# A change to a kernel

A Trainium2 kernel in raw Bass. Each change is traced through the code before it is run; then its result is given, and at the end why.

## The inputs

From the reference program:

~~~python
D_MODEL = 1024
BATCH = 1
SEQ = 512
DEPTH = 1
D_PLE = 256
HEAD_DIM = 64
ROPE_DIM = HEAD_DIM // 4
ROPE_THETA = 500000.0
N_HEADS_A = 8
N_HEADS_B = 8
WIDTH_A = N_HEADS_A * HEAD_DIM
WIDTH_B = N_HEADS_B * HEAD_DIM
N_IDX_HEADS = 8
IDX_DIM = 64
TOPK_MAX = 256
Q_BLOCK = 128
EPS = 1e-6
NEG = -1e30
SPLITS = (WIDTH_A, HEAD_DIM, HEAD_DIM, WIDTH_A,
          N_IDX_HEADS * IDX_DIM, IDX_DIM, N_IDX_HEADS,
          WIDTH_B, WIDTH_B, WIDTH_B, N_HEADS_B, WIDTH_B)
D_IN = sum(SPLITS)
ROPE_THETA_2 = 10000.0
BLOCK = 128
SWA_HEADS = 8
SWA_KV_HEADS = 2
SWA_GROUP = SWA_HEADS // SWA_KV_HEADS
WINDOW = 128
MLA_HEADS = 8
MLA_NOPE_DIM = 64
MLA_ROPE_DIM = 32
MLA_V_DIM = 64
MLA_QK_DIM = MLA_NOPE_DIM + MLA_ROPE_DIM
Q_LORA_RANK = 384
KV_LORA_RANK = 256
D_FF = -(-8 * D_MODEL // (3 * 256)) * 256
IN_WIDTH = int(sum(IN_SIZES))
IN_OFFSETS = [int(v) for v in np.cumsum(IN_SIZES)[:-1]]
_drawn_inputs = setup_inputs
def setup_inputs(seed=0):
    out = dict(first_inputs(seed))
    for name, value in second_inputs(seed + 1).items():
        if name != "x":
            out[name + "_2"] = value
    return out
def setup_inputs(seed=0):
    import zlib
    import numpy as np
    out = dict(_drawn_inputs(seed))
    spreads = {}
    factors = {'g_post': 4.427,
     'g_ple': 4.707,
     'mix_norm_g_2': 8.0,
     'swa_sinks_2': 182.463,
     'q_norm_g_2': 8.0,
     'kv_norm_g_2': 8.0,
     'ffn_norm_g_2': 5.708,
     'final_norm_g_2': 23.931}
    for name, (base, spread) in spreads.items():
        noise = np.random.default_rng([zlib.crc32(name.encode()), seed]).standard_normal(out[name].shape)
        drawn = base * np.exp(spread * noise) if base else spread * noise
        out[name] = __import__('jax').numpy.asarray(drawn.astype(out[name].dtype))
    for name, factor in factors.items():
        out[name] = (out[name] * factor).astype(out[name].dtype)
    return out
~~~

## The kernel

This version passes the check below. Parts that the changes do not touch are left out, as marked.

~~~python
from contextlib import ExitStack
import numpy as np
import concourse.bass as bass
from concourse import mybir
F32 = mybir.dt.float32
F32R = mybir.dt.float32r
BF16 = mybir.dt.bfloat16
ALU = mybir.AluOpType
ACT = mybir.ActivationFunctionType
P = 128
S = 512
NB = S // P
D = 1024
KD = D // P
DH = 64
# ... lines 16 to 22 left out
QR, KVR, MR = 384, 256, 32
MQK = DH + MR
# ... lines 25 to 28 left out
O2_Q, O2_KV, O2_QL, O2_KVL, O2_GA, O2_GB = 0, 512, 768, 1152, 1440, 2464
# ... lines 30 to 56 left out
    for n, half, freqs in (
        ("1", 8, f(500000.0) ** (-np.arange(8, dtype=f) / f(8))),
        ("2", 32, f(10000.0) ** (-np.arange(0, 64, 2, dtype=f) / f(64))),
        ("3", 16, f(10000.0) ** (-np.arange(0, 32, 2, dtype=f) / f(32))),
    ):
# ... lines 62 to 65 left out
def plan_weights():
    chunks, units = [], {}
    def unit(name, rows, per, pieces):
        first, n = len(chunks), sum(w for _, _, w in pieces)
        sizes = per if isinstance(per, list) else [per] * (rows // P // per)
        k = 0
        for size in sizes:
            off, ps = 0, []
            for arr, col, w in pieces:
                ps.append((arr, k * P, col, w, off))
                off += w
            assert size * n <= CH
            chunks.append((size, n, ps, k))
            k += size
        units[name] = (first, len(sizes), rows // P, n)
    w1, w2 = "w_in", "w_in_2"
# ... lines 82 to 91 left out
    for n, arr in (("ya", "w_branch_a"), ("yb", "w_branch_b")):
# ... lines 93 to 100 left out
    for i in range(2):
        unit(f"pg{i}", D, 4, [("w_ple_gate", 512 * i, 512)])
    unit("sq", D, 4, [(w2, O2_Q, 512)])
    unit("skv", D, 8, [(w2, O2_KV, 256)])
# ... lines 105 to 117 stand in the diff
        unit(f"f{i}", D, 4, [("w_gate_2", 256 * i, 256), ("w_up_2", 256 * i, 256)])
    unit("down", DFF, 2, [("w_down_2", 0, D)])
    return chunks, units
CHUNKS, UNITS = plan_weights()
# ... lines 122 to 132 left out
def band_keys(b):
    return max(b - 1, 0), b + 1
# ... lines 135 to 154 stand in the diff
RING = 5
LAG_R, LAG_T, LAG_HI, LAG_LO, LAG_PV = 2, 4, 4, 5, 8
def plan_banks():
    count = [0] * 8
    use = {}
    def fill(stage, banks):
        use[stage] = []
        for b in banks:
# ... lines 163 to 192 stand in the diff
    fill("norm3", [6, 7])
    fill("sq", four); fill("norm4", [6, 7]); fill("skv", four)
    fill("ql", four); fill("kvl", four)
# ... lines 196 to 206 stand in the diff
        fill(f"f{i}", four)
    fill("xr", list(range(8))); fill("down", list(range(8)))
    return use
USE = plan_banks()
def build(nc, dram, out):
    ctx = ExitStack()
    with ctx:
        def sb(name, shape, dt=F32):
            return ctx.enter_context(nc.sbuf_tensor(name, shape, dt))
        def sem(name):
            return ctx.enter_context(nc.semaphore(name))
        def place(name, offset, shape, dt=F32):
            with ExitStack() as st:
                if offset:
                    st.enter_context(nc.sbuf_tensor("below_" + name, [P, int(offset * 256)], F32))
                return st.enter_context(nc.sbuf_tensor(name, shape, dt))
# ... lines 223 to 241 left out
        aH = sb("aH", [P, KD, S], F32R)
        aL = sb("aL", [P, KD, S], F32R)
        rB = sb("rB", [P, S])
        ssum = sb("ssum", [P, S])
        sq = sb("sq", [P, 2, S])
# ... lines 247 to 270 left out
        gA, gB = place("gA", 115, [P, NB, S]), place("gB", 32, [P, NB, S])
        sgM = [place("sgM0", 123, [P, NB, S]), place("sgM1", 0, [P, NB, S])]
        spA = place("spA", 44, [P, NB, H, P], F32R)
        sg, tmp = place("sg", 16, [P, 2, S]), place("tmp", 20, [P, 2, S])
        pH, pL = place("pH", 24, [P, 2, S], F32R), place("pL", 28, [P, 2, S], F32R)
        pr = place("pr", 32, [P, 2, S])
        uH, uL = place("uH", 40, [P, KD, S], F32R), place("uL", 56, [P, KD, S], F32R)
        yA, yB = place("yA", 72, [P, KD, S]), place("yB", 88, [P, KD, S])
# ... lines 279 to 291 left out
        kvl = place("kvl", 88, [P, NB, KVR + MR])
        ckH, ckL = place("ckH", 20, [P, 2, S], F32R), place("ckL", 24, [P, 2, S], F32R)
        mk = [place(f"mk{i}", 6 * i, [P, NB, 4, MQK]) for i in range(2)]
        uq = [place(f"uq{i}", 92.5 - 80.5 * i, [P, NB, QR]) for i in range(2)]
        mvS = place("mvS", 44, [P, 2, NB, H, DH], F32R)
# ... lines 297 to 303 stand in the diff
        fH, fL = place("fH", 16, [P, NF, S], F32R), place("fL", 60, [P, NF, S], F32R)
        fg, fu = place("fg", 104, [P, 2, S]), place("fu", 108, [P, 2, S])
        gfin = place("gfin", 104, [P, D])
        xr = xT[:, :, :].rearrange("p a b -> p (a b)").rearrange("p (b d) -> p b d", b=NB)
        oT, eT = yB, yA
# ... lines 309 to 331 left out
        u_mul, u_hi_ready, u_lo_ready = sem("u_mul"), sem("u_hi_ready"), sem("u_lo_ready")
# ... lines 333 to 339 left out
        sg_ready, z_ready = sem("sg_ready"), sem("z_ready")
# ... lines 341 to 357 left out
        def wait_filled(eng, stage, i):
            b, n = USE[stage][i]
            eng.wait_ge(filled[b], n + 1)
        def wait_emptied(eng, stage, i):
            b, n = USE[stage][i]
            eng.wait_ge(emptied[b], n + 1)
        def bank_of(stage, i):
            return bank[USE[stage][i][0]]
        def empties(ins, stage, i):
            ins.then_inc(emptied[USE[stage][i][0]], 1)
# ... lines 368 to 395 left out
        block = ctx.enter_context(nc.Block())
        @block.sync
        def _(sp_):
            sp_.dma_start(gv[:], dram["gains"]).then_inc(gains_landed, 16)
            xv = dram["xT"].rearrange("(k p) t -> p k t", p=P)
            def load(c):
# ... lines 402 to 406 left out
                for arr, r0, c0, w, off in ps:
                    src = dram[arr][0, r0:r0 + per * P, c0:c0 + w].rearrange("(k p) n -> p k n", p=P)
# ... lines 409 to 426 left out
            for c in range(2, len(CHUNKS)):
# ... lines 428 to 445 left out
                if c == UNITS["wo0"][0] + 1:
                    sp_.wait_ge(u_lo_ready, 16)
                    sp_.dma_start(xT[:], xv).then_inc(x_back, 16)
                if c == UNITS["m2"][0]:
                    sp_.wait_ge(u_lo_ready, 8)
                    sp_.dma_start(pr[:], dram["pT"].rearrange("(k p) t -> p k t", p=P)).then_inc(p_landed, 16)
# ... lines 452 to 458 stand in the diff
                    sp_.wait_ge(ff_lo, NF)
                    sp_.dma_start(gfin[:], dram["final_norm_g_2"].broadcast_to([P, D])).then_inc(small_landed, 16)
# ... lines 461 to 465 left out
        def _(pool):
            pool.memset(ones[:], 1.0).then_inc(ones_ready, 1)
            next_chunk = [0]
            def lo_through(c_end):
                for c in range(next_chunk[0], min(c_end + 1, len(CHUNKS))):
                    n = CHUNKS[c][0] * CHUNKS[c][1]
                    pool.wait_ge(w_hi_ready, c + 1)
                    pool.tensor_tensor(out=w_lo[:, c % 2, 0:n], in0=w_raw[:, c % 2, 0:n],
                                       in1=w_hi[:, c % 2, 0:n].bitcast(F32), op=ALU.subtract).then_inc(w_lo_ready, 1)
                    next_chunk[0] = c + 1
# ... lines 476 to 481 left out
            def lo_quarter(c, q):
                n = CHUNKS[c][0] * CHUNKS[c][1] // 4
                at = slice(q * n, q * n + n)
                if q == 0:
                    pool.wait_ge(w_hi_ready, c + 1)
                ins = pool.tensor_tensor(out=w_lo[:, c % 2, at], in0=w_raw[:, c % 2, at],
# ... lines 488 to 491 left out
            def scale_rows(name, sc_):
                a = ATT[name]
                for i in range(NU):
                    h, b = a.units[i]
                    n = (a.keys(b)[1] - a.keys(b)[0]) * P
                    pool.wait_ge(row_inv, a.index * NU + i + 1)
                    s = sc_[:, i % RING, 0:n]
# ... lines 499 to 505 stand in the diff
                        pool.wait_ge(scaled, a.index * NU + i + 1)
                        split_head(h + 2)
            def split_pair(j):
                for p, t in enumerate((qbT, kbT)):
                    pool.wait_ge(pair_hi_ready, 2 * j + p + 1)
                    pool.tensor_tensor(out=pair_lo(p, j), in0=t[:, j, :], in1=pair_hi(p, j).bitcast(F32),
                                       op=ALU.subtract).then_inc(pair_lo_ready, 1)
            def split_head(h):
                for p, (t, m_) in enumerate(((mqT, mQ), (mkT, mK))):
                    pool.wait_ge(mla_hi_ready, 2 * h + p + 1)
                    pool.tensor_tensor(out=m_[0:MQK, h % 2, 1, :], in0=t[0:MQK, h, :],
                                       in1=m_[0:MQK, h % 2, 0, :].bitcast(F32), op=ALU.subtract).then_inc(mla_lo_ready, 1)
                pool.wait_ge(mla_lo_ready, 2 * h + 2)
# ... lines 519 to 521 left out
            lo_through(UNITS["ga"][0] + 1)
# ... lines 523 to 531 stand in the diff
            lo_through(len(CHUNKS) - 1)
        @block.scalar
        def _(act):
            nxt = [0]
            def hi_through(c_end):
                for c in range(nxt[0], min(c_end + 1, len(CHUNKS))):
                    n = CHUNKS[c][0] * CHUNKS[c][1]
                    act.wait_ge(w_landed[c % 2], landed[c])
                    if c >= 2:
                        wait_used(act, c - 2)
                    act.activation(w_hi[:, c % 2, 0:n], w_raw[:, c % 2, 0:n], ACT.Copy).then_inc(w_hi_ready, 1)
                    nxt[0] = c + 1
            def ahead(unit):
                first, n, _, _ = UNITS[unit]
                hi_through(first + n)
            def evac(stage, i, dst, src=None, scale=1.0):
                wait_filled(act, stage, i)
                src = bank_of(stage, i)[:] if src is None else src
                empties(act.activation(dst, src, ACT.Copy, scale=scale), stage, i)
            def square(n, j, src):
                base = 8 * (n - 1)
# ... lines 553 to 559 left out
            def hi_half(c, q):
                n = CHUNKS[c][0] * CHUNKS[c][1] // 2
                at = slice(q * n, q * n + n)
# ... lines 563 to 569 left out
            def silu(g, j):
# ... lines 571 to 576 stand in the diff
                for i in range(NU + LAG_PV + 1):
                    if i > LAG_PV and (i - LAG_PV) % NB == 0:
                        h = (i - LAG_PV) // NB - 1
# ... lines 580 to 582 left out
                    if LAG_HI <= i < NU + LAG_HI:
# ... lines 584 to 587 left out
                        act.activation(p_views(a, u, pt, 0), t_view(a, u), ACT.Copy).then_inc(p_hi, 1)
                    if 0 <= i < NU:
# ... lines 590 to 592 left out
                        act.wait_ge(biased, a.index * NU + i + 1)
                        act.activation(s, s, ACT.Exp, bias=nbias[:, i:i + 1], scale=scale,
                                       accum_out=sums[:, i:i + 1]).then_inc(exped, 1)
# ... lines 596 to 607 stand in the diff
                for b in range(NB):
                    act.activation(st[:, b, :, 0:DH], tm_[:, b, :].rearrange("p (h d) -> p h d", h=H),
                                   ACT.Copy).then_inc(split_hi, 1)
            def twice_high(dst, src):
                for c in range(2):
                    act.activation(dst[:, :, c * DH:(c + 1) * DH], src, ACT.Copy).then_inc(split_hi, 1)
# ... lines 614 to 659 left out
            exps("fox", sp, pT, attB)
# ... lines 661 to 665 left out
            for j in range(H):
                evac("t.qa", j, qaS[:, j, :])
            hi_through(UNITS["m0"][0] + 1)
            exps("dsa", sp, pT, attA)
# ... lines 670 to 687 stand in the diff
                        act.activation(sg[:, j % 2, :], sg[:, j % 2, :], ACT.Sigmoid).then_inc(sg_ready, 1)
                        if n >= 2:
                            t = 4 * (n - 2) + j
                            if t >= 1:
                                hi_z(t - 1, y, zH, base)
                hi_z(7, y, zH, base)
# ... lines 694 to 700 stand in the diff
            for n in range(2):
                ahead(f"wo{n}")
# ... lines 703 to 769 left out
            for stage, tiles, dst, g, base in (("t.cq", 3, cqH, "q", 0), ("t.ck", 2, ckH, "kv", 3)):
                for j in range(tiles):
# ... lines 772 to 778 stand in the diff
                ahead(f"uq{i}")
                for b in range(NB):
                    evac(f"uq{i}", b, uq[i][:, b, :], src=bank_of(f"uq{i}", b)[:, 0:QR])
                ahead(f"ukv{i}")
                for b in range(NB):
                    src = bank_of(f"ukv{i}", b)[:].rearrange("p (h d) -> p h d", h=4)
# ... lines 785 to 798 stand in the diff
                wait_emptied(act, f"wp{j // 4}", j % 4)
                act.activation(aH[:, j, :], xT[:, j, :], ACT.Copy, scale=gv[:, GV["ffn"] + j:GV["ffn"] + j + 1]).then_inc(a_hi_ready, 1)
# ... lines 801 to 824 left out
        def _(dve):
            steps, ropes = [0], [0]
            def link(ins):
                steps[0] += 1
                ins.then_inc(dve_step, 1)
                dve.wait_ge(dve_step, steps[0])
            def mult(o, a, b):
                return dve.tensor_tensor(out=o, in0=a, in1=b, op=ALU.mult)
            def add_sq(n, j):
                base = 8 * (n - 1)
# ... lines 835 to 874 left out
            def evac(stage, i, dst, src=None):
                wait_filled(dve, stage, i)
                empties(dve.tensor_copy(dst, bank_of(stage, i)[:] if src is None else src), stage, i)
            def softmax(name, sc_, pt, k_bias):
                a = ATT[name]
                scale = MQK ** -0.5 if name == "mla" else DH ** -0.5
                for i in range(NU + LAG_LO):
# ... lines 882 to 899 left out
                    if 0 <= i < NU:
# ... lines 901 to 904 left out
                        else:
                            dve.tensor_scalar(nbias[:, i:i + 1], mx[:, i:i + 1], -scale, None,
                                              ALU.mult).then_inc(biased, 1)
                    if i >= LAG_LO:
                        u = i - LAG_LO
                        dve.wait_ge(p_hi, a.index * NU + u + 1)
# ... lines 911 to 913 left out
                    if name == "fox" and i in PAIR_HI_AT:
# ... lines 915 to 923 stand in the diff
            def split_pair(j):
# ... lines 925 to 929 left out
            def split_head(h):
                if h >= 2:
                    wait_filled(dve, "mla.l", NB * (h - 1) - 1)
                for t, m_ in ((mqT, mQ), (mkT, mK)):
                    dve.tensor_copy(m_[0:MQK, h % 2, 0, :], t[0:MQK, h, :]).then_inc(mla_hi_ready, 1)
            splits = [0]
            def split_low(tm_, st):
                for b in range(NB):
                    splits[0] += 1
                    dve.wait_ge(split_hi, splits[0])
                    dve.tensor_tensor(out=st[:, b, :, DH:P], in0=tm_[:, b, :].rearrange("p (h d) -> p h d", h=H),
                                      in1=st[:, b, :, 0:DH].bitcast(F32), op=ALU.subtract).then_inc(split_lo, 1)
            def twice_low(dst, hi, src):
                splits[0] += 2
                dve.wait_ge(split_hi, splits[0])
# ... lines 945 to 957 stand in the diff
                    link(mult(y[1][:, t, :], sg[:, q % 2, :], y[1][:, t, :]))
                    dve.tensor_tensor(out=y[0][:, t, :], in0=y[0][:, t, :], in1=y[1][:, t, :],
                                      op=ALU.add).then_inc(z_ready, 1)
                def low(t):
                    dve.wait_ge(u_hi_ready, 2 * base + 8 + t + 1)
# ... lines 963 to 969 stand in the diff
                    if 1 <= q <= 16:
                        prod(q - 1)
                    if q >= 10:
                        low(q - 10)
# ... lines 974 to 1024 left out
            for b in range(1, NB):
                lo, hi = span[b]
                ins = dve.tensor_tensor(out=sc[:, hi - P:hi], in0=sc[:, hi - P:hi], in1=tab("causal")[:, 3 * P:4 * P],
# ... lines 1028 to 1066 left out
                    lambda h, b: tab("causal")[:, 3 * P:4 * P] if b == 0 else sc[:, span[b][0]:span[b][1]])
            dve.wait_ge(*att_done("fox"))
# ... lines 1069 to 1075 stand in the diff
                        dve.wait_ge(u_lo_ready, i - 1)
                    dve.wait_ge(gate_ready, i + 1)
                    mult(tmp[:, i % 2, :], att[:, i % 4, :], g[:, i % 4, :]).then_inc(u_mul, 1)
                if i >= 1:
# ... lines 1080 to 1086 stand in the diff
                                  op=ALU.subtract).then_inc(p_lo_ready, 1)
            def residual(n, gname, after, gnext):
# ... lines 1089 to 1151 left out
            dve.wait_ge(*att_done("swa"))
            wait_emptied(dve, "swa.t", NU - 1)
            for i in range(2):
                for b in range(NB):
# ... lines 1156 to 1190 stand in the diff
                    wait_filled(dve, f"wp{j // 4}", j % 4)
                    empties(dve.tensor_tensor(out=xT[:, j, :], in0=bank_of(f"wp{j // 4}", j % 4)[:], in1=xT[:, j, :],
# ... lines 1193 to 1219 left out
            for step in range(NB + 1):
                if step < NB:
                    for half in range(2):
# ... lines 1223 to 1226 left out
                        ins = dve.tensor_tensor(out=part, in0=bank_of("down", i)[:], in1=part, op=ALU.add)
# ... lines 1228 to 1235 left out
        def _(pe):
# ... lines 1237 to 1243 left out
            def gemm(unit, in_hi, in_lo, token_major, in_ready=None, between=None, k_first=0, by_rows=False):
                first, n_chunks, _, _ = UNITS[unit]
                for c in range(first, first + n_chunks):
                    if c != first + n_chunks - 1 or by_rows:
                        for k in range(CHUNKS[c][0]):
                            if between and CHUNKS[c][3] + k == UNITS[unit][2] - 1:
                                between()
                            for j in range(4):
                                part(unit, c, j, in_hi, in_lo, token_major, in_ready, k_first, k, k + 1)
                    else:
                        for j in range(4):
                            part(unit, c, j, in_hi, in_lo, token_major, in_ready, k_first, 0, CHUNKS[c][0])
            def part(unit, c, j, in_hi, in_lo, token_major, in_ready, k_first, k0, k1):
                first, n_chunks, total, n = UNITS[unit]
# ... lines 1258 to 1263 left out
                wh, wl = w_view(w_hi, c), w_view(w_lo, c)
                for k in range(k0, k1):
                    kk = CHUNKS[c][3] + k
                    if in_ready and j == 0:
                        in_ready(kk)
                    ah, al = in_hi[:, k_first + kk, :], in_lo[:, k_first + kk, :]
                    if token_major:
                        tok = slice(j * P, (j + 1) * P)
                        o = out_b[:, 0:n]
                        pairs = ((ah[:, tok], wh[:, k, :]), (ah[:, tok], wl[:, k, :]), (al[:, tok], wh[:, k, :]))
                    else:
# ... lines 1275 to 1299 left out
            def side(name, at, to):
                units = SIDE[name]
                steps = [(u, *s) for u, groups in zip(units, (((0, 1), (2, 3)), (range(NB),))) for s in side_steps(u, groups)]
                for u, c, j, k in steps[at:to]:
# ... lines 1304 to 1311 stand in the diff
                        k0, k1 = a.keys(b)
                        if b == 0 and name == "fox":
# ... lines 1314 to 1319 left out
                            ins = pe.matmul(o, q, k, start=(m == 0), stop=(m == len(pairs) - 1))
                        if name == "fox":
# ... lines 1322 to 1329 stand in the diff
                        k0, k1 = a.keys(b)
                        pe.wait_ge(scaled, a.index * NU + u + 1)
                        o = open_bank(name + ".t", u)
                        for at, kb in enumerate(p_order(a, h, b)):
                            src = sc_[:, u % RING, (kb - k0) * P:(kb - k0 + 1) * P]
                            ins = pe.transpose(o[:, at * P:(at + 1) * P], src, ident[:])
                        fills(ins, name + ".t", u)
                    if i >= LAG_PV + NB - 1 and (i - LAG_PV + 1) % NB < 2:
                        h, half = (i - LAG_PV + 1) // NB - 1, (i - LAG_PV + 1) % NB
# ... lines 1339 to 1345 left out
                        for kb in ((0, 3), (1, 2))[half]:
                            q0, q1 = a.queries(kb)
                            cols = slice(q0 * P, q1 * P)
                            at = p_place(a, h, kb, q0)
                            for m, (vp, pp) in enumerate(((0, 0), (0, 1), (1, 0))):
                                probs = pt[:, pp, at:at + q1 - q0, :].rearrange("p k q -> p (k q)")
                                ins = pe.matmul(o[:, cols], values(h, kb, vp), probs,
                                                start=(kb == 0 and m == 0), stop=(kb == 2 and m == 2),
# ... lines 1354 to 1361 stand in the diff
                def wait(kk):
                    pe.wait_ge(a_hi_ready, 8 * n + kk + 1)
                    pe.wait_ge(a_lo_ready, 8 * n + kk + 1)
                return wait
            def u_from(stage, n):
                def wait(kk):
                    if stage:
                        wait_emptied(pe, stage, n + kk)
                    else:
                        pe.wait_ge(u_lo_ready, n + kk + 1)
                return wait
# ... lines 1373 to 1401 left out
                ins = pe.matmul(o[0:H, :], lf[:, 3, jb * H:(jb + 1) * H], tab("cum")[:, (3 - jb) * P:(3 - jb) * P + S],
                                start=(jb == 0), stop=(jb == NB - 1))
# ... lines 1404 to 1409 stand in the diff
            for k in range(CHUNKS[first][0]):
                for j in range(NB):
                    part("gb", first, j, aH, aL, False, None, 0, k, k + 1)
            for j in range(H):
                if j == 0:
                    pe.wait_ge(split_lo, 2 * NB + 6)
# ... lines 1416 to 1421 stand in the diff
                      lambda h, kb, m: vaS[:, m, kb, :], sp, pT)
            for n, u in enumerate(("ya0", "ya1", "yb0", "yb1")):
# ... lines 1424 to 1442 left out
            for j in range(H):
                turn_tile("t.sq", j, lambda b: sp2[:, b, j, :].bitcast(F32))
# ... lines 1445 to 1453 stand in the diff
            for j in range(H):
                wait_emptied(pe, "t.sq", j)
# ... lines 1456 to 1459 left out
            def turn_mq(i):
                pe.wait_ge(roped, 6 + 2 * NB + i)
                for j in range(4):
                    turn_tile(f"t.mq{i}", j, lambda b: uq[i][:, b, j * MQK:(j + 1) * MQK], rows=MQK)
            def turn_mk(i):
                pe.wait_ge(kr_copied, 2)
                pe.wait_ge(mk_ready, 4 * i + 4)
                for j in range(4):
# ... lines 1468 to 1479 stand in the diff
                q, k = mQ[0:MQK, h % 2], mK[0:MQK, h % 2]
# ... lines 1481 to 1490 stand in the diff
            spread(5)
            for f in range(1, DFF // 256):
                gemm(f"f{f}", aH, aL, False)
            for i in range(8):
                b, half = i // 2, i % 2
# ... lines 1496 to 1499 left out
            first, n_chunks, _, _ = UNITS["down"]
            for c in range(first, first + n_chunks):
# ... lines 1502 to 1505 left out
                per = CHUNKS[c][0]
                for i in range(8):
                    b, half = i // 2, i % 2
# ... lines 1509 to 1511 left out
                    for k in range(per):
                        kk = (c - first) * per + k
# ... lines 1514 to 1523 left out
def kernel(**inputs):
# ... lines 1525 to 1535 left out
    dram = {n: nc.dram_tensor(f"in_{n}", a.shape, mybir.dt.from_np(a.dtype), kind="ExternalInput").ap()
# ... lines 1537 to 1541 left out
~~~

## The check

Each version is built for the chip and then run in the instruction-level simulator with its race detector on. The run must end, and the outputs must be finite and agree with the reference within bounds. A version can fail by a data race, a semaphore race, a deadlock, NaN or inf, wrong values, a read of memory that it has not written, or a refusal by the build. The simulator fills memory that was never written with NaN and refuses most reads of bytes that still belong to an earlier tile. The race detector takes semaphore waits and drains, with what follows from them, as order. Queue order serves between TensorE's matmuls and transposes, except in the row-tile case below; on another engine it does not order a compute instruction's write after an earlier compute instruction's read, whatever the distance. It also counts as data races, when nothing orders them, two engines on one PSUM bank and 32-partition quadrant, reads included; two matmuls from different row tiles of one tiling mode into one bank and quadrant; and two Pool instructions in which different Q7 cores both read or both write the same 16 partitions, the cores being counted from each operand's start partition. A wait on an engine's compute instruction covers its earlier compute instructions. Most reads of SBUF or PSUM bytes last written under another tensor's name are refused, padding included.

## Change 1, to the kernel above

~~~diff
--- before.py
+++ after.py
@@ -105,13 +105,15 @@
     unit("ql", D, 4, [(w2, O2_QL, QR)])
     unit("kvl", D, 4, [(w2, O2_KVL, KVR + MR)])
     for i in range(2):
+        unit(f"n{i}", D, 4, [(w2, O2_GA + 512 * i, 512)])
+    for i in range(2):
         unit(f"uq{i}", QR, 3, [("w_uq_2", 384 * i, 384)])
         unit(f"ukv{i}", KVR, 2, [("w_ukv_2", 512 * i, 512)])
-    for n, arr in (("za", "w_o_swa_2"), ("zb", "w_o_mla_2")):
-        for i in range(2):
+    for i in range(2, 4):
+        unit(f"n{i}", D, 4, [(w2, O2_GA + 512 * i, 512)])
+    for i in range(2):
+        for n, arr in (("za", "w_o_swa_2"), ("zb", "w_o_mla_2")):
             unit(f"{n}{i}", WA, 4, [(arr, 512 * i, 512)])
-    for i in range(4):
-        unit(f"n{i}", D, 4, [(w2, O2_GA + 512 * i, 512)])
     for i in range(2):
         unit(f"wp{i}", D, 4, [("w_out_2", 512 * i, 512)])
     for i in range(DFF // 256):
@@ -135,20 +137,22 @@
 ATT = {n: Attn(n, i, k) for i, (n, k) in enumerate((("fox", causal_keys), ("dsa", causal_keys),
                                                     ("swa", band_keys), ("mla", causal_keys)))}
 NU = NB * H
-SIDE = {"fox": ("ga", "qa"), "dsa": ("m0", "m1")}
+SIDE = {"fox": ("ga", "qa"), "dsa": ("m0", "m1"), "swa": ("n0", "n1"), "mla": ("n2", "n3")}
 def side_steps(unit, groups):
     first, n, _, _ = UNITS[unit]
     return [(c, j, k) for tiles in groups for c in range(first, first + n) for j in tiles
             for k in range(CHUNKS[c][0])]
-SIDE_FIRST, SIDE_ALL, SIDE_FROM = 8, 32, 2
-SIDE_TAIL, SIDE_NEXT = 29, 38
-SIDE_HI, SIDE_LO = (20, 27), (20, 27)
-def side_count(i):
-    done = SIDE_FIRST + min(SIDE_ALL - SIDE_FIRST, max(0, i - SIDE_FROM + 1))
-    return done + 2 * max(0, i - SIDE_TAIL + 1)
-def side_end(tile):
+SIDE_ALL, SIDE_FROM, SIDE_NEXT = 32, 2, 38
+SIDE_FIRST = {"fox": 8, "dsa": 8, "swa": 8, "mla": 16}
+SIDE_TAIL = {"fox": (29, 2), "dsa": (29, 2), "swa": (29, 2), "mla": (22, 1)}
+SIDE_SPLIT = {"fox": (20, 27), "dsa": (20, 27), "swa": (20, 27), "mla": (12, 19)}
+def side_count(name, i):
+    first, (start, per) = SIDE_FIRST[name], SIDE_TAIL[name]
+    done = first + min(SIDE_ALL - first, max(0, i - SIDE_FROM + 1))
+    return done + per * max(0, i - start + 1)
+def side_end(name, tile):
     step = 12 + 4 * (tile % 2) + 16 * (tile // 2)
-    return next(i for i in range(NU + 9) if side_count(i) >= step)
+    return next(i for i in range(NU + 9) if side_count(name, i) >= step)
 PAIR_HI_AT, PAIR_LO_AT = {1: 1, 5: 2, 13: 3}, {0: 1, 3: 2, 11: 3}
 ROUNDS_FIRST, ROUNDS_NEXT = 10, 3
 PT_W = NB * (NB + 1)
@@ -163,30 +167,28 @@
             use[stage].append((b, count[b]))
             count[b] += 1
     four = [0, 1, 2, 3]
-    def attention(name, side=False):
+    def attention(name):
         a = ATT[name]
         use[name + ".l"], use[name + ".t"], use[name + ".o"] = [], [], []
         for i in range(NU):
-            for stage, b in ((".l", (4, 5)[i % 2] if side else (4, 5, 2)[i % 3]), (".t", (6, 7, 3)[i % 3])):
+            for stage, b in ((".l", (4, 5)[i % 2]), (".t", (6, 7, 3)[i % 3])):
                 use[name + stage].append((b, count[b]))
                 count[b] += 1
         for h in range(H):
-            b = 0 if side else h % 2
-            use[name + ".o"].append((b, count[b]))
-            count[b] += 1
-        if side:
-            fill(SIDE[name][0], [1, 2, 1, 2])
-            fill(SIDE[name][1], [1, 2, 4, 5])
+            use[name + ".o"].append((0, count[0]))
+            count[0] += 1
+        fill(SIDE[name][0], [1, 2, 1, 2])
+        fill(SIDE[name][1], [1, 2, 4, 5])
     fill("qi", four); fill("norm1", [6, 7]); fill("sm", four)
     fill("qb", four)
     fill("t.qi", [4, 5, 6, 7] * 2); fill("t.ki", [4, 5])
     fill("idx", [4 + i % 4 for i in range(24)])
     fill("t.ka", [4, 5]); fill("cum", [6])
     fill("kb", four); fill("vb", four)
-    attention("fox", True)
+    attention("fox")
     fill("gb", four)
     fill("t.qa", [6, 7, 4, 5] * 2)
-    attention("dsa", True)
+    attention("dsa")
     for n in ("ya0", "ya1", "yb0", "yb1", "m2", "m3", "wo0", "wo1", "e0"):
         fill(n, four)
     fill("norm2", [6, 7]); fill("e1", four); fill("pg0", four); fill("pg1", four)
@@ -196,11 +198,12 @@
     fill("t.sq", [4, 5, 6, 7] * 2); fill("t.sk", [4, 5, 6, 7])
     fill("t.cq", [4, 5, 6]); fill("t.ck", [7, 4])
     attention("swa")
-    fill("uq0", four); fill("ukv0", four); fill("t.mq0", [4, 5, 6, 7])
-    fill("uq1", four); fill("t.mk0", [4, 5, 6, 7])
-    fill("ukv1", four); fill("t.mq1", [4, 5, 6, 7]); fill("t.mk1", [4, 5, 6, 7])
+    for i in range(2):
+        fill(f"uq{i}", four); fill(f"ukv{i}", [4, 5, 6, 7])
+    fill("t.mq0", [4, 5, 6, 7]); fill("t.mk0", [0, 3, 4, 5])
+    fill("t.mq1", [6, 7, 0, 3]); fill("t.mk1", [4, 5, 6, 7])
     attention("mla")
-    for n in ("za0", "za1", "zb0", "zb1", "n0", "n1", "n2", "n3", "wp0", "wp1"):
+    for n in ("za0", "zb0", "za1", "zb1", "wp0", "wp1"):
         fill(n, four)
     fill("f0", four); fill("norm5", [6, 7])
     for i in range(1, DFF // 256):
@@ -297,7 +300,11 @@
         mqT, mkT = place("mqT", 60, [P, H, S]), place("mkT", 76, [P, H, S])
         mQ, mK = place("mQ", 28, [P, 2, 2, S], F32R), place("mK", 36, [P, 2, 2, S], F32R)
         oB = place("oB", 20, [P, NB, S])
-        sg2 = place("sg2", 16, [P, 2, S])
+        sgN0, sgN1, sgN3 = place("sgN0", 115, [P, NB, S]), place("sgN1", 123, [P, NB, S]), place("sgN3", 28, [P, NB, S])
+        sgN2 = place("sgN2", 110.5, [P, S])
+        gates2 = ([sgN0[:, j, :] for j in range(NB)] + [sgN1[:, j, :] for j in range(NB)]
+                  + [sq[:, 0, :], sq[:, 1, :], ssum[:], sgN2[:]] + [sgN3[:, j, :] for j in range(NB)])
+        gates1 = [t[:, j, :] for t in sgM for j in range(NB)]
         uH2, uL2 = place("uH2", 40, [P, KD, S], F32R), place("uL2", 56, [P, KD, S], F32R)
         yA2, yB2 = place("yA2", 72, [P, KD, S]), place("yB2", 88, [P, KD, S])
         NF = DFF // P
@@ -452,7 +459,7 @@
                 if c == UNITS["skv"][0]:
                     sp_.wait_ge(x_new, 16)
                     sp_.dma_start(x_dram, xT[:].rearrange("p k t -> p (k t)")).then_inc(x_stored, 16)
-                if c == UNITS["n0"][0]:
+                if c == UNITS["za0"][0]:
                     wait_emptied(sp_, "mla.o", H - 1)
                     sp_.dma_start(xT[:].rearrange("p k t -> p (k t)"), x_dram).then_inc(x_back, 16)
                 if c == UNITS["down"][0] + 4:
@@ -499,7 +506,7 @@
                     pool.tensor_scalar(s, s, rsum[:, i:i + 1], 1.0, ALU.mult, ALU.mult).then_inc(scaled, 1)
                     if name == "fox" and i in PAIR_LO_AT:
                         split_pair(PAIR_LO_AT[i])
-                    for n, at in enumerate(SIDE_LO if name in SIDE else ()):
+                    for n, at in enumerate(SIDE_SPLIT[name]):
                         if at <= i < at + 4:
                             lo_quarter(UNITS[SIDE[name][1]][0] + n, i - at)
                     if name == "mla" and b == NB - 1 and h + 2 < H:
@@ -523,9 +530,9 @@
             scale_rows("fox", sp)
             lo_through(UNITS["m0"][0] + 1)
             scale_rows("dsa", sp)
-            lo_through(UNITS["kvl"][0] + UNITS["kvl"][1])
+            lo_through(UNITS["n0"][0] + 1)
             scale_rows("swa", sc2)
-            lo_through(UNITS["ukv1"][0] + UNITS["ukv1"][1])
+            lo_through(UNITS["n2"][0] + 1)
             for h in range(2):
                 split_head(h)
             scale_rows("mla", sc2)
@@ -571,6 +578,10 @@
                 wait_emptied(act, ("ga", "gb")[g], j)
                 t = (gA, gB)[g][:, j, :]
                 act.activation(t, t, ACT.Silu).then_inc(gate_ready, 1)
+            def gate_sigmoid(block, q):
+                wait_emptied(act, ("m", "n")[block - 1] + str(q // NB), q % NB)
+                t = (gates1, gates2)[block - 1][q]
+                act.activation(t, t, ACT.Sigmoid).then_inc(sg_ready, 1)
             def exps(name, sc_, pt, att):
                 a = ATT[name]
                 scale = MQK ** -0.5 if name == "mla" else DH ** -0.5
@@ -596,12 +607,14 @@
                         if name == "swa":
                             act.activation(rsum[:, i:i + 1], snk[:, 0, h:h + 1], ACT.Exp,
                                            bias=nbias[:, i:i + 1]).then_inc(sinked, 1)
-                    for n, at in enumerate(SIDE_HI if name in SIDE else ()):
+                    for n, at in enumerate(SIDE_SPLIT[name]):
                         if at <= i < at + 2:
                             hi_half(UNITS[SIDE[name][1]][0] + n, i - at)
                     if name == "dsa" and i > NU:
                         silu((i - NU - 1) // NB, (i - NU - 1) % NB)
-                    if name in SIDE and SIDE_NEXT <= i < SIDE_NEXT + 2:
+                    if name == "mla" and i > NU:
+                        gate_sigmoid(2, i - NU - 1)
+                    if SIDE_NEXT <= i < SIDE_NEXT + 2:
                         hi_half(UNITS[SIDE[name][1]][0] + 2, i - SIDE_NEXT)
             def split_high(tm_, st, n_roped):
                 act.wait_ge(roped, n_roped)
@@ -670,18 +683,17 @@
             for i in range(8):
                 act.wait_ge(u_mul, i + 1)
                 act.activation(uH[:, i, :], tmp[:, i % 2, :], ACT.Copy).then_inc(u_hi_ready, 1)
-            ahead("ya0")
-            def mix(first, names, y, zH, sg, base, early):
-                for q in range(4 * len(early)):
-                    wait_emptied(act, f"{names[2]}{q // 4}", q % 4)
-                    t = early[q // 4][:, q % 4, :]
-                    act.activation(t, t, ACT.Sigmoid).then_inc(sg_ready, 1)
+                if i == 3:
+                    ahead("ya0")
+            def mix(names, y, zH, sg, base):
+                for q in range(8):
+                    gate_sigmoid(1, q)
                 for n, (u, t) in enumerate(((names[0] + "0", y[0]), (names[0] + "1", y[0]),
                                             (names[1] + "0", y[1]), (names[1] + "1", y[1]))):
                     ahead(u)
                     for j in range(NB):
                         evac(u, j, t[:, 4 * (n % 2) + j, :])
-                for n in range(len(early), 4):
+                for n in range(2, 4):
                     ahead(f"{names[2]}{n}")
                     for j in range(NB):
                         wait_emptied(act, f"{names[2]}{n}", j)
@@ -694,7 +706,7 @@
             def hi_z(t, y, zH, base):
                 act.wait_ge(z_ready, base + t + 1)
                 act.activation(zH[:, t, :], y[0][:, t, :], ACT.Copy).then_inc(u_hi_ready, 1)
-            mix(None, ("ya", "yb", "m"), (yA, yB), uH, sg, 0, sgM)
+            mix(("ya", "yb", "m"), (yA, yB), uH, sg, 0)
             for j in range(2):
                 act.wait_ge(p_landed, 16)
                 act.activation(pH[:, j, :], pr[:, j, :], ACT.Copy).then_inc(p_hi_ready, 1)
@@ -772,7 +784,7 @@
                     wait_filled(act, stage, j)
                     act.activation(dst[:, j, :], bank_of(stage, j)[:], ACT.Copy,
                                    scale=gv[:, GV[g] + j:GV[g] + j + 1]).then_inc(c_hi_ready, 1)
-            hi_through(UNITS["kvl"][0] + UNITS["kvl"][1])
+            hi_through(UNITS["n0"][0] + 1)
             exps("swa", sc2, pT2, oA)
             wait_emptied(act, "swa.t", NU - 1)
             for i in range(2):
@@ -785,14 +797,27 @@
                     wait_filled(act, f"ukv{i}", b)
                     act.activation(mk[i][:, b, :, 0:DH], src[:, :, 0:DH], ACT.Copy).then_inc(mk_ready, 1)
                     act.activation(mvS[:, 0, b, 4 * i:4 * i + 4, :], src[:, :, DH:2 * DH], ACT.Copy).then_inc(split_hi, 1)
-            wait_emptied(act, "t.mk1", 3)
-            hi_through(UNITS["ukv1"][0] + UNITS["ukv1"][1])
+            hi_through(UNITS["n2"][0] + 1)
+            for i in range(2):
+                for j in range(4):
+                    evac(f"t.mk{i}", j, mkT[0:MQK, 4 * i + j, :], src=bank_of(f"t.mk{i}", j)[0:MQK, :])
+            wait_emptied(act, "t.mq1", 3)
             exps("mla", sc2, pT2, oB)
             for i in range(8):
                 o = (oA, oB)[i // 4]
                 act.wait_ge(*att_done("swa" if i < 4 else "mla"))
                 act.activation(uH2[:, i, :], o[:, i % 4, :], ACT.Copy).then_inc(u_hi_ready, 1)
-            mix(None, ("za", "zb", "n"), (yA2, yB2), uH2, sg2, 8, ())
+                if i == 3:
+                    ahead("za0")
+            for q in range(8, 16):
+                gate_sigmoid(2, q)
+            ahead("zb0")
+            for t in range(KD):
+                if t in (3, 7):
+                    ahead(f"za{t // 4}" if t == 3 else "zb1")
+                if t == 4:
+                    ahead("zb1")
+                hi_z(t, (yA2, yB2), uH2, 8)
             for j in range(KD):
                 if j % 4 == 0:
                     ahead(f"wp{j // 4}")
@@ -915,9 +940,10 @@
                         split_pair(PAIR_HI_AT[i])
                     if name == "mla" and i < NU and i % NB == NB - 1 and i // NB + 2 < H:
                         split_head(i // NB + 2)
-                    for j in range(NB if name in SIDE else 0):
-                        if i == side_end(j) + 1:
-                            gate_tile(SIDE[name][0], j, (gA if name == "fox" else sgM[0])[:, j, :])
+                    for j in range(NB):
+                        if i == side_end(name, j) + 1:
+                            gate_tile(SIDE[name][0], j, {"fox": gA[:, j, :], "dsa": gates1[j], "swa": gates2[j],
+                                                         "mla": gates2[2 * NB + j]}[name])
             def gate_tile(unit, j, dst):
                 wait_filled(dve, unit, j)
                 empties(mult(dst, bank_of(unit, j)[:], rB[:]), unit, j)
@@ -945,13 +971,12 @@
                 for c in range(2):
                     dve.tensor_tensor(out=dst[:, :, c * DH:(c + 1) * DH], in0=src,
                                       in1=hi[:, :, c * DH:(c + 1) * DH].bitcast(F32), op=ALU.subtract).then_inc(split_lo, 1)
-            def mix(names, y, zH, zL, sg, base, early):
+            def mix(names, y, zH, zL, sg, base):
                 def prod(q):
                     dve.wait_ge(sg_ready, 2 * base + q + 1)
                     if q < 8:
                         wait_emptied(dve, f"{names[0]}{q // 4}", q % 4)
-                        gate = early[q // 4][:, q % 4, :] if q // 4 < len(early) else sg[:, q % 2, :]
-                        link(mult(y[0][:, q, :], gate, y[0][:, q, :]))
+                        link(mult(y[0][:, q, :], gates1[q], y[0][:, q, :]))
                         return
                     t = q - 8
                     wait_emptied(dve, f"{names[1]}{t // 4}", t % 4)
@@ -963,7 +988,7 @@
                     dve.tensor_tensor(out=zL[:, t, :], in0=y[0][:, t, :], in1=zH[:, t, :].bitcast(F32),
                                       op=ALU.subtract).then_inc(u_lo_ready, 1)
                 for q in range(18):
-                    if 4 * len(early) <= q < 16:
+                    if 8 <= q < 16:
                         n, j = q // 4, q % 4
                         wait_filled(dve, f"{names[2]}{n}", j)
                         empties(mult(sg[:, q % 2, :], bank_of(f"{names[2]}{n}", j)[:], rB[:]), f"{names[2]}{n}", j)
@@ -1069,7 +1094,7 @@
             dve.wait_ge(*att_done("dsa"))
             for i in range(9):
                 if i >= 5:
-                    gate_tile("m1", i - 5, sgM[1][:, i - 5, :])
+                    gate_tile("m1", i - 5, gates1[NB + i - 5])
                 if i < 8:
                     att, g = ((attA, gA), (attB, gB))[i // 4]
                     if i >= 2:
@@ -1080,7 +1105,7 @@
                     dve.wait_ge(u_hi_ready, i)
                     dve.tensor_tensor(out=uL[:, i - 1, :], in0=tmp[:, (i - 1) % 2, :],
                                       in1=uH[:, i - 1, :].bitcast(F32), op=ALU.subtract).then_inc(u_lo_ready, 1)
-            mix(("ya", "yb", "m"), (yA, yB), uH, uL, sg, 0, sgM)
+            mix(("ya", "yb", "m"), (yA, yB), uH, uL, sg, 0)
             for j in range(2):
                 dve.wait_ge(p_hi_ready, j + 1)
                 dve.tensor_tensor(out=pL[:, j, :], in0=pr[:, j, :], in1=pH[:, j, :].bitcast(F32),
@@ -1156,35 +1181,57 @@
                     kr = kvl[:, b, KVR:KVR + MR].rearrange("p (o d) -> p o d", o=1).broadcast_to([P, 4, MR])
                     ins = dve.tensor_copy(mk[i][:, b, :, DH:MQK], kr)
                 ins.then_inc(kr_copied, 1)
+            for j in range(NB):
+                gate_tile("n1", j, gates2[NB + j])
             for i in range(2):
                 for b in range(NB):
                     wait_emptied(dve, f"uq{i}", b)
                 uq4 = uq[i][:, :, :].rearrange("p b (h d) -> p b h d", h=4)
                 rope_blocks(uq4[:, :, :, DH:MQK], 4, 16, "3", rp3)
-                if i == 1:
-                    for j in range(4):
-                        evac("t.mk0", j, mkT[0:MQK, j, :], src=bank_of("t.mk0", j)[0:MQK, :])
-                    wait_emptied(dve, "t.mk0", 3)
-                    for h in range(2):
-                        split_head(h)
                 for b in range(NB):
                     splits[0] += 1
                     dve.wait_ge(split_hi, splits[0])
                     src = bank_of(f"ukv{i}", b)[:].rearrange("p (h d) -> p h d", h=4)
                     empties(dve.tensor_tensor(out=mvS[:, 1, b, 4 * i:4 * i + 4, :], in0=src[:, :, DH:2 * DH],
                                               in1=mvS[:, 0, b, 4 * i:4 * i + 4, :].bitcast(F32), op=ALU.subtract), f"ukv{i}", b)
+            for i in range(2):
                 for j in range(4):
                     evac(f"t.mq{i}", j, mqT[0:MQK, 4 * i + j, :], src=bank_of(f"t.mq{i}", j)[0:MQK, :])
-            for j in range(4):
-                evac("t.mk1", j, mkT[0:MQK, 4 + j, :], src=bank_of("t.mk1", j)[0:MQK, :])
+                if i == 0:
+                    wait_emptied(dve, "t.mq0", 3)
+                    wait_emptied(dve, "t.mk0", 3)
+                    for h in range(2):
+                        split_head(h)
             wait_emptied(dve, "t.mk1", 3)
             softmax("mla", sc2, pT2, lambda h, b: tab("causal")[:, (3 - b) * P:4 * P])
             for i in range(8):
+                if i >= 4:
+                    gate_tile("n3", i - 4, gates2[3 * NB + i - 4])
                 o = (oA, oB)[i // 4]
                 dve.wait_ge(u_hi_ready, 16 + i + 1)
                 dve.tensor_tensor(out=uL2[:, i, :], in0=o[:, i % 4, :], in1=uH2[:, i, :].bitcast(F32),
                                   op=ALU.subtract).then_inc(u_lo_ready, 1)
-            mix(("za", "zb", "n"), (yA2, yB2), uH2, uL2, sg2, 8, ())
+            def low_z(t):
+                dve.wait_ge(u_hi_ready, 24 + t + 1)
+                dve.tensor_tensor(out=uL2[:, t, :], in0=yA2[:, t, :], in1=uH2[:, t, :].bitcast(F32),
+                                  op=ALU.subtract).then_inc(u_lo_ready, 1)
+            for half in range(2):
+                for j in range(NB):
+                    t = NB * half + j
+                    dve.wait_ge(sg_ready, 16 + t + 1)
+                    wait_filled(dve, f"za{half}", j)
+                    empties(mult(yA2[:, t, :], bank_of(f"za{half}", j)[:], gates2[t]), f"za{half}", j)
+                for j in range(NB):
+                    t = NB * half + j
+                    dve.wait_ge(sg_ready, 24 + t + 1)
+                    wait_filled(dve, f"zb{half}", j)
+                    empties(mult(yB2[:, t, :], bank_of(f"zb{half}", j)[:], gates2[8 + t]), f"zb{half}", j)
+                    wait_emptied(dve, f"zb{half}", j)
+                    dve.tensor_tensor(out=yA2[:, t, :], in0=yA2[:, t, :], in1=yB2[:, t, :],
+                                      op=ALU.add).then_inc(z_ready, 1)
+                    if j >= 1:
+                        low_z(t - 1)
+                low_z(NB * half + NB - 1)
             dve.wait_ge(x_back, 32)
             for j in range(9):
                 if j < 8:
@@ -1304,8 +1351,6 @@
                     part(u, c, j, aH, aL, u == "qa", None, 0, k, k + 1)
             def attention(name, scores, values, sc_, pt, v_stage=None):
                 a = ATT[name]
-                if name in SIDE:
-                    side(name, 0, SIDE_FIRST)
                 for i in range(NU + LAG_PV + 1):
                     if i < NU:
                         h, b = a.units[i]
@@ -1322,8 +1367,7 @@
                             ins = pe.matmul(o[:, b * P:(b + 1) * P], ident16[:], diag16[:], start=False, stop=True,
                                             skip_group_check=True)
                         fills(ins, name + ".l", i)
-                    if name in SIDE:
-                        side(name, side_count(i - 1), side_count(i))
+                    side(name, side_count(name, i - 1), side_count(name, i))
                     if LAG_T <= i < NU + LAG_T:
                         u = i - LAG_T
                         h, b = a.units[u]
@@ -1354,8 +1398,7 @@
                                                 skip_group_check=True)
                         if half == 1:
                             fills(ins, name + ".o", h)
-                if name in SIDE:
-                    side(name, side_count(NU + LAG_PV), 2 * SIDE_ALL)
+                side(name, side_count(name, NU + LAG_PV), 2 * SIDE_ALL)
             def stacked(q, k):
                 return lambda h, qs_, ks_: ((q(h)[:, qs_], k(h, 0)[:, ks_]), (q(h)[:, qs_], k(h, 1)[:, ks_]))
             def a_ready(n):
@@ -1404,6 +1447,7 @@
             fills(ins, "cum", 0)
             gemm("kb", aH, aL, False)
             gemm("vb", aH, aL, True)
+            side("fox", 0, SIDE_FIRST["fox"])
             attention("fox", stacked(lambda h: fQ[:, h % 2, :], lambda h, m: fK[:, h % 2, m, :]),
                       lambda h, kb, m: vbS[:, m, kb, (h // 2) * P:(h // 2 + 1) * P], sp, pT, "vb")
             first = UNITS["gb"][0]
@@ -1416,6 +1460,7 @@
                 turn_tile("t.qa", j, lambda b: spA[:, b, j, :].bitcast(F32))
                 if j % 2:
                     part("gb", first + 1, j // 2, aH, aL, False, None, 0, 0, CHUNKS[first + 1][0])
+            side("dsa", 0, SIDE_FIRST["dsa"])
             for j in range(H):
                 wait_emptied(pe, "t.qa", j)
             attention("dsa", stacked(lambda h: qaS[:, h, :], lambda h, m: kaS[:, m, :]),
@@ -1445,9 +1490,11 @@
             pe.wait_ge(split_lo, 3 * NB + 10)
             for j in range(4):
                 turn_tile("t.sk", j, lambda b: kd2[:, j // 2, j % 2, b, :].bitcast(F32))
+            side("swa", 0, 4)
             pe.wait_ge(ql_scaled, 4)
             for j in range(3):
                 turn_tile("t.cq", j, lambda b: ql[:, b, j * P:(j + 1) * P])
+            side("swa", 4, SIDE_FIRST["swa"])
             pe.wait_ge(ql_scaled, 8)
             for j in range(2):
                 turn_tile("t.ck", j, lambda b: kvl[:, b, j * P:(j + 1) * P])
@@ -1468,12 +1515,13 @@
                     turn_tile(f"t.mk{i}", j, lambda b: mk[i][:, b, j, :], rows=MQK)
             gemm("uq0", cqH, cqL, True, u_from("t.cq", 0))
             gemm("ukv0", ckH, ckL, True, u_from("t.ck", 0))
-            turn_mq(0)
             gemm("uq1", cqH, cqL, True)
-            turn_mk(0)
             gemm("ukv1", ckH, ckL, True)
-            turn_mq(1)
-            turn_mk(1)
+            for i in range(2):
+                turn_mq(i)
+                side("mla", 8 * i, 8 * i + 4)
+                turn_mk(i)
+                side("mla", 8 * i + 4, 8 * i + 8)
             for j in range(4):
                 wait_emptied(pe, "t.mk1", j)
             def mla_scores(h, qs_, ks_):
@@ -1481,10 +1529,8 @@
                 return ((q[:, 0, qs_], k[:, 0, ks_]), (q[:, 0, qs_], k[:, 1, ks_]), (q[:, 1, qs_], k[:, 0, ks_]))
             attention("mla", mla_scores,
                       lambda h, kb, m: mvS[:, m, kb, 2 * (h // 2):2 * (h // 2) + 2, :].rearrange("p h d -> p (h d)"), sc2, pT2, "ukv1")
-            for n, u in enumerate(("za0", "za1", "zb0", "zb1")):
-                gemm(u, uH2, uL2, False, u_from(None, 16 + 4 * (n // 2)), k_first=4 * (n // 2))
-            for n in range(4):
-                gemm(f"n{n}", aH, aL, False)
+            for n, u in enumerate(("za0", "zb0", "za1", "zb1")):
+                gemm(u, uH2, uL2, False, u_from(None, 16 + 4 * (n % 2)), k_first=4 * (n % 2))
             for n in range(2):
                 gemm(f"wp{n}", uH2, uL2, False, u_from(None, 24))
             gemm("f0", aH, aL, False, a_ready(3), lambda: norm(5), by_rows=True)
~~~

### Trace

1. Hunks in the diff's order.
- Weight plan: after `kvl` come n0, n1, then uq0, ukv0, uq1, ukv1, n2, n3, then za0, zb0, za1, zb1, wp0, wp1.
- `SIDE` gains swa and mla, and the counts become per name.
- Bank plan: `.l` on 4, 5; `.o` on 0; side tiles on 1, 2, 4, 5. The t.mq/t.mk banks are redrawn, and za/zb are interleaved.
- SBUF: sgN0 at 115, sgN1 at 123, sgN3 at 28, sgN2 at 110.5; `sq` and `ssum` become gates.
- Sync: the xT reload moves to chunk za0.
- Pool: new lo splits and `lo_through` ends.
- ACT: `gate_sigmoid`, t.mk evacuation, a new block-2 tail with `hi_z`.
- DVE: gate tiles for n0..n3, a new z loop with `low_z`.
- PE: side steps moved out of `attention`, new gemm order.

2. Chunk order against use. PE uses n0, n1 (swa side), uq0, ukv0, uq1, ukv1, n2, n3 (mla side), za0, zb0, za1, zb1. This is the planned order. Steps 0..31 of a side pair alternate both chunks of its first unit; 32..63 use the second unit.
For swa, count(i)=8+min(24, i-1). Chunk n0.0 is last used at step 23, reached at i=17; n1.0 is split from i=20. n0.1 ends with count 32 at i=25, and n1.1 is split from 27. n1.0 ends with count 48 at i=36, and uq0 is split at 38.
For mla, count(i)=16+min(16, i-1), so 24 at i=9 and 32 at i=17, against splits at 12 and 19. The tail reaches 48 at i=37, and za0 is split at 38. The order holds.

3. Does an mla side tile block on bank 4 while scores need it? Step 40 opens n3 tile 2 in bank 4 when count reaches 41, at i=30 (32+30-21). Score unit 30 goes into bank 4 just before, in the same trip, and unit 31 takes bank 5. `fill` numbers n3 after all `.l` uses, so tile 2 waits for unit 30's release. DVE's trip 30 needs p_hi of unit 25, whose transpose PE issued at i=29. No cycle shows. Tile 3 opens bank 5 at i=34, after unit 31.

4. n2 tiles 0 and 1 end at steps 12 and 16, within count(0)=16, so `side_end` gives 0 and DVE gates them at its i=1. PE opens tile 2 (step 16) at i=2 and needs that release. DVE's trip 1 needs score unit 1, already issued. n2 tiles 2 and 3 are gated at i=14 and 18, inside the 37 trips.

5. mla preparation. DVE no longer evacuates t.mk1, so does its `wait_emptied(dve, "t.mk1", 3)` still cover its own mqT writes for heads 4..7? Not by itself for banks 0 and 3. ACT has `wait_emptied(act, "t.mq1", 3)` before `exps("mla")`, and DVE's trips from i=5 wait on p_hi, which ACT posts after that. Head 4 is split at i=11, so the chain closes. Heads 0..3 are covered by the waits on t.mq0 tile 3 and t.mk0 tile 3.

6. Gate buffers. sgN3 (28..36) lies on mQ. n3 tile 0 completes at step 52, after the last mla score matmul, and DVE's `wait_filled` orders its write behind those reads. `ssum` and `sq` as gates: DVE passes `wait_emptied(dve, f"zb{half}", j)` before later reuse. The neighbours of 110.5 and 115..131 during swa are left out and are not guessed at.

7. sg_ready counts. Block 1 gives 1..16. mla trips 33..40 give 17..24 for q 0..7, and the loop after gives 25..32. DVE waits 16+t+1 and 24+t+1. These match.

8. Sync at za0 waits for mla.o of head 7, which ACT releases at i=40, while ACT splits za0 at i=38. Whether `load(c)` stands before this condition is in left-out lines, so this stays open.

9. ACT's tail: `ahead("zb0")` splits through za1. Trip t=3 asks for `za0`, already done, so nothing. t=4 asks for `zb1`, which splits zb1 and the first chunk of wp0. PE reaches zb1 only then; hi_z(0..3) need only za0 and zb0. No cycle, only delay.

10. What does `hi_z` write, and who still reads it? `hi_z(t, (yA2, yB2), uH2, 8)` waits `z_ready` >= 8+t+1 and then writes `zH[:, t, :]`, that is uH2[:, t, :]. PE now runs
`for n, u in enumerate(("za0", "zb0", "za1", "zb1")): gemm(u, uH2, uL2, ..., k_first=4 * (n % 2))`.
So za1 (n=2) reads uH2 and uL2 tiles 0..3, and zb1 (n=3) reads tiles 4..7. Both need the attention outputs.

11. Trip t=0. DVE multiplies za0 tile 0, later zb0 tile 0, adds, and increments z_ready to 9. That needs za0 and zb0 tile 0 filled, not za1. ACT's hi_z(0) then overwrites uH2[:, 0, :]. PE's za1 tile 0 starts after za0's last use of bank 0 and zb0 tile 0's release, and reads uH2[:, 0, 0:S] as its moving operand. Between that read and the ACT write there is no semaphore. The last waits of ACT before it are `wait_used` of za0 (for splitting za1) and z_ready 9; neither covers za1.

12. Could PE's own waits order them? `u_from(None, 16)` asks u_lo_ready >= 17..20, met long before. That lets za1 proceed and holds back no ACT write. Likewise `low_z(0)` on DVE writes uL2[:, 0, :] after u_hi_ready 25, again with nothing from za1.

13. Middle and last trips. t=3: uH2[:, 3, :] is rewritten after z_ready 12, with za1 possibly still running. t=4: z_ready 13 needs only zb1 tile 0. zb1 is one chunk computed tile by tile, so tiles 1..3 still read uH2[:, 4..7, :] while hi_z(4) writes. The earlier order computed all four za/zb units before the first z write; the interleaving by half removed that separation. The Trainium skill's architecture page says that engines run in parallel and only semaphores order them, so this is unordered on every schedule.

14. Weighing. The deciding fault is ACT writing uH2 tiles 0..3 (and DVE uL2) against the za1 matmuls. Wrong values would follow too, but the race detector should meet the unordered pair first. The one rival is the open point of step 8, a hang only if the hidden load follows the condition. The forecast is a data race on uH2/uL2.

Verdict before the run: it fails with a data race (chance of passing: 4 in 100).

### Result

The version failed with a data race.

~~~text
RaceCondition: Single-core race (core 0)
READ(uH2) without proper synchronization with prior op WRITE(uH2) which is Activation instruction #708, but this READ is only synchronized with Activation instructions through #707.
Prior Instruction I-2518 : ACT Activation wait:S[z_ready]>=9 out=[dt.float32r@uH2_set:[[4096, 128], [1, 512]]] in=[dt.float32@yA2_set:[[4096, 128], [1, 512]], 0, 1, 0] func=ActivationFunctionType.Copy  update:S[u_hi_ready]++1
Current Instruction I-10613 :  PE Matmult wait:S[u_lo_ready]>=17 out=[dt.float32@bank0_set:[[512, 128], [1, 512]]] in=[dt.float32r@uH2_set:[[4096, 128], [1, 512]], dt.float32r@w_hi_set:[[4096, 128], [1, 128]]] start_tensor_calc=True stop_tensor_calc=False tile_size=(128, 128) tile_position=(0, 0) 
~~~

## Trying a fix

Steps 11 to 13 found this. Activation #708, I-2518, waiting `z_ready` >= 9, is `hi_z(0)`; PE's I-10613, waiting `u_lo_ready` >= 17, is a `za1` read of uH2 tile 0. The repair tried here holds z writes until `za1` and `zb1` finish, without DVE waiting for them early.

~~~diff
--- before.py
+++ after.py
@@ -813,9 +813,8 @@
                 gate_sigmoid(2, q)
             ahead("zb0")
+            ahead("zb1")
             for t in range(KD):
-                if t in (3, 7):
-                    ahead(f"za{t // 4}" if t == 3 else "zb1")
-                if t == 4:
-                    ahead("zb1")
+                if t % NB == 0:
+                    wait_filled(act, ("za1", "zb1")[t // NB], NB - 1)
                 hi_z(t, (yA2, yB2), uH2, 8)
             for j in range(KD):
@@ -1230,7 +1229,6 @@
                     dve.tensor_tensor(out=yA2[:, t, :], in0=yA2[:, t, :], in1=yB2[:, t, :],
                                       op=ALU.add).then_inc(z_ready, 1)
-                    if j >= 1:
-                        low_z(t - 1)
-                low_z(NB * half + NB - 1)
+            for t in range(KD):
+                low_z(t)
             dve.wait_ge(x_back, 32)
             for j in range(9):
~~~

ACT writes uH2 tiles 0..3 only after `za1` tile 3 is filled, and tiles 4..7 after `zb1` tile 3; DVE's uL2 writes inherit that order through `u_hi_ready`. DVE now releases every za/zb bank before its first `low_z`, and ACT splits `zb1` before its first wait, so no cycle appears. Counts stay 24+t+1. The remaining risk is a fault in the hidden lines or in the reused gate space that this race hid, which weighs less. Chance of passing: 85 in 100.

The patched version passed the check.

The run confirms that z writes held behind `za1` and `zb1` pass; the patched version was not run on a chip. The patch cures the fault and keeps the interleaved units. The added wait on `zb1` is needed. The added wait on `za1` repeats an order: `ahead("zb1")`, now before the loop, also splits the first chunk of `wp0` into the half of `w_hi` that `za1` used, after `wait_used` of `za1`. The body of `wait_used` is left out, but it must cover that chunk's last use for the split to be safe. The first half's z sums are still formed before the second half's products; only their high and low parts are taken later. DVE's `low_z` loop comes later than the fault demands: tiles 0 to 3 could be taken in the second half's loop. The message names no unit. The first matmul of `za0` has the same wait and bank, but `z_ready` reaches 9 only after `za0` tile 0 is filled, so the read is that of `za1`.

## Why change 1 failed

The deciding rule, that two engines are ordered only by semaphore waits and drains and what follows from them, comes from the check's account of its race detector and from the architecture page of the Trainium skill. A reader's wait that old data already met orders no later write. Before the change all four za and zb units preceded n0 to n3, and DVE's `wait_filled` on those gates stood before every z add. A chip would be harmed: za1 could multiply z in place of attention output.

The trace in hindsight. The forecast was right. Steps 10 and 11 decided it. The counts of steps 2 to 4 recompute: 24 at i=17, 48 at i=36, 41 at i=30, gates at 14 and 18. Step 12's `uL2` twin and step 13's second overlap, zb1 against `hi_z(4)`, were not reported; the patched version orders both. The open doubt of step 8, a hang at the za0 load, is settled in the simulator by the passing run, which keeps that condition. Step 6 left the places 110.5 and 115 to 131 open because of unseen lines; of their occupants, gA at 115 and sgM0 at 123 are printed.

To carry over. When work is reordered and a result is written over input tiles, list which later units still read those tiles. Then check that the writer waits, directly or through a chain, for the last of those reads, since a reader's wait on the old data does not hold back the write.
